# A change to a kernel

A Trainium2 kernel in raw Bass. Each change is traced through the code before it is run; then its result is given, and at the end why.

## The inputs

From the reference program:

~~~python
D_MODEL = 1024
BATCH = 1
SEQ = 256
DEPTH = 2
GRID_W = 64
CTX_LEN = 256
D_INNER = 2 * D_MODEL
SSD_WIDTH = D_INNER // 2
SSD_HEAD_DIM = 64
SSD_HEADS = SSD_WIDTH // SSD_HEAD_DIM
SSD_GROUPS = 2
SSD_STATE = 128
SSD_TAPS = 5
SSD_CHUNK = 128
CONF_WIDTH = D_INNER // 4
CONF_TAPS = 31
SC_WIDTH = D_INNER // 4
SC_TAPS = 3
D_FF = 2816
N_MOD = 9
MACARON_WEIGHT = 0.5
EPS = 1e-6
GN = SSD_GROUPS * SSD_STATE
XBC_WIDTH = SSD_WIDTH + 2 * GN
SSD_IN = XBC_WIDTH + 2 * SSD_HEADS
IN_WIDTH = SSD_IN + SSD_WIDTH + 2 * CONF_WIDTH + 3 * SC_WIDTH
kernel_name = "hybrid_ssd_conformer_shortconv_dit_block"
_drawn_inputs = setup_inputs
def setup_inputs(seed: int = 0) -> dict:
    key = jax.random.key(seed)
    ks = iter(jax.random.split(key, 32))
    nrm = lambda shape, s: jax.random.normal(next(ks), shape, jnp.float32) * s
    L = DEPTH
    dt0 = jnp.exp(jax.random.uniform(next(ks), (L, 2, SSD_HEADS), jnp.float32, np.log(1e-3), np.log(1e-1)))
    return {
        'x': nrm((BATCH, SEQ, D_MODEL), 1.0),
        'c': nrm((BATCH, D_MODEL), 1.0),
        'ctx': nrm((BATCH, CTX_LEN, D_MODEL), 1.0),
        'c_ctx': nrm((D_MODEL,), 1.0),
        'w_mod': nrm((L, D_MODEL, N_MOD * D_MODEL), D_MODEL ** -0.5),
        'b_mod': nrm((L, N_MOD * D_MODEL), 0.02),
        'norm_pre': 1.0 + nrm((L, 3, D_MODEL), 0.05),
        'norm_post': 1.0 + nrm((L, 3, D_MODEL), 0.05),
        'ffn_w_gate': nrm((L, 2, D_MODEL, D_FF), D_MODEL ** -0.5),
        'ffn_w_up': nrm((L, 2, D_MODEL, D_FF), D_MODEL ** -0.5),
        'ffn_w_down': nrm((L, 2, D_FF, D_MODEL), D_FF ** -0.5),
        'w_in': nrm((L, D_MODEL, IN_WIDTH), D_MODEL ** -0.5),
        'ssd_conv_w': nrm((L, SSD_TAPS, XBC_WIDTH), SSD_TAPS ** -0.5),
        'ssd_conv_b': nrm((L, XBC_WIDTH), 0.02),
        'ssd_dt_bias': dt0 + jnp.log(-jnp.expm1(-dt0)),
        'ssd_a_log': jnp.log(jax.random.uniform(next(ks), (L, 2, SSD_HEADS), jnp.float32, 1.0, 16.0)),
        'ssd_d': 1.0 + nrm((L, SSD_HEADS), 0.1),
        'ssd_norm': 1.0 + nrm((L, SSD_WIDTH), 0.05),
        'conf_conv_w': nrm((L, CONF_TAPS, CONF_WIDTH), CONF_TAPS ** -0.5),
        'conf_conv_b': nrm((L, CONF_WIDTH), 0.02),
        'conf_ln_g': 1.0 + nrm((L, CONF_WIDTH), 0.05),
        'conf_ln_b': nrm((L, CONF_WIDTH), 0.02),
        'sc_conv_w': nrm((L, SC_TAPS, SC_WIDTH), SC_TAPS ** -0.5),
        'sc_conv_b': nrm((L, SC_WIDTH), 0.02),
        'w_out': nrm((L, D_INNER, D_MODEL), D_INNER ** -0.5),
    }
def setup_inputs(seed=0):
    import zlib
    import numpy as np
    out = dict(_drawn_inputs(seed))
    spreads = {}
    factors = {'ssd_conv_b': 7.398,
     'ssd_d': 6.263,
     'ssd_norm': 3.129,
     'conf_conv_b': 8.0,
     'conf_ln_g': 5.852,
     'conf_ln_b': 35.163,
     'sc_conv_b': 7.854,
     'ctx': 4.19}
    for name, (base, spread) in spreads.items():
        noise = np.random.default_rng([zlib.crc32(name.encode()), seed]).standard_normal(out[name].shape)
        drawn = base * np.exp(spread * noise) if base else spread * noise
        out[name] = jnp.asarray(drawn.astype(out[name].dtype))
    for name, factor in factors.items():
        out[name] = (out[name] * factor).astype(out[name].dtype)
    return out
~~~

## The kernel

This version passes the check below. Parts that the changes do not touch are left out, as marked.

~~~python
from contextlib import ExitStack
import concourse.bass as bass
from concourse import mybir
F32 = mybir.dt.float32
F32R = mybir.dt.float32r
ALU = mybir.AluOpType
ACT = mybir.ActivationFunctionType
P = 128
CTX = 256
TOK = 512
TT = TOK // P
GRID = 64
# ... lines 13 to 17 left out
        self.sem, self.base, self.count = sem, 0, 0
    def inc(self, n=1):
        self.count += n
        return self.sem
    def at(self, k):
        return k + self.base if not isinstance(k, int) or k > 0 else self.base
# ... lines 24 to 34 left out
def r32(ap):
    return ap.bitcast(F32)
def panel_src(w, k0, kn, c0):
    return w[k0 * P:(k0 + kn) * P, bass.ds(c0, 2 * P)].rearrange("(k p) n -> p k n", p=P)
def load_panel(K, sp, slot, src, kn):
    sp.dma_start(K.raw[:, slot, 0:kn, :], src).then_inc(K.raw_full[slot].inc(16), 16)
def weight_hi(K, act, panel_k, slot, half, kn, nth):
    act.wait_ge(K.raw_full[slot].sem, K.raw_full[slot].landed(panel_k))
    act.wait_ge(K.half_done.sem, K.half_done.at(nth - 1))
    ins = K.nc.scalar.activation(K.wh[:, half, 0:kn, :], K.raw[:, slot, 0:kn, half * P:half * P + P],
                                 ACT.Copy)
    ins.then_inc(K.hi_done.inc(), 1)
# ... lines 47 to 52 stand in the diff
    act.wait_ge(K.raw_full[0].sem, K.raw_full[0].own())
    act.wait_ge(K.half_done.sem, K.half_done.own())
    for half in range(2):
        ins = K.nc.scalar.activation(K.wh[:, half, :, :], K.raw[:, 0, :, half * P:half * P + P], ACT.Copy)
        ins.then_inc(K.hi_done.inc(), 1)
def split_ahead_dve(K, dve):
    for half in range(2):
        dve.wait_ge(K.hi_done.sem, K.hi_done.own(1 - half))
        ins = K.nc.vector.tensor_tensor(K.wl[:, half, :, :], K.raw[:, 0, :, half * P:half * P + P],
                                        r32(K.wh[:, half, :, :]), ALU.subtract)
        ins.then_inc(K.lo_done.inc(), 1)
def product_half(K, pe, bank, half, kn, xh, xl, tok, first, last, nth, ready=None, after_k=None):
    t0, tn = tok
    pe.wait_ge(K.lo_done.sem, K.lo_done.at(nth + 1))
    for k in range(kn):
        if ready:
            pe.wait_ge(ready[0].sem, ready[0].at(ready[1] + k + 1))
        h, l = xh(k)[:, t0:t0 + tn], xl(k)[:, t0:t0 + tn]
        K.nc.tensor.matmul(bank[:, 0:tn], K.wh[:, half, k, :], h, start=first and k == 0, stop=False)
        K.nc.tensor.matmul(bank[:, 0:tn], K.wh[:, half, k, :], l, start=False, stop=False)
        ins = K.nc.tensor.matmul(bank[:, 0:tn], K.wl[:, half, k, :], h, start=False, stop=last and k == kn - 1)
        if after_k and k < kn - 1:
            after_k(k)
    ins.then_inc(K.half_done.inc(), 1)
def product_first_pair(K, pe, banks, uh, ul, tok):
    t0, tn = tok
    behind = 3
    pe.wait_ge(K.lo_done.sem, K.lo_done.at(2))
    for step in range(8 + behind):
        for half, k in ((0, step), (1, step - behind)):
# ... lines 83 to 97 left out
    ins = K.nc.scalar.activation(K.mod_split[:, 0], K.raw_mod[:, :, parity * P:parity * P + P], ACT.Copy)
# ... lines 99 to 101 left out
    ins = K.nc.vector.tensor_tensor(K.mod_split[:, 1], K.raw_mod[:, :, parity * P:parity * P + P],
                                    r32(K.mod_split[:, 0]), ALU.subtract)
# ... lines 104 to 113 left out
        ins = K.nc.tensor.matmul(out, cond, split[:, :, k, :], start=h == group_h and k == 0, stop=True, skip_group_check=True)
    ins.then_inc(K.mod_mm.inc(), 1)
def mod_rows_dve(K, dve, h, group):
# ... lines 117 to 122 left out
    K.nc.vector.tensor_tensor(rows, rows, parts[:, 1], ALU.add).then_inc(K.mod_row.inc(), 1)
# ... lines 124 to 127 left out
        ins = K.nc.tensor.transpose(K.bank[7][:, t * P:t * P + P], K.rows[:, t * P:t * P + P], K.ident[:, :])
    ins.then_inc(K.mod_fold.inc(), 1)
def mod_out_dve(K, dve, layer, q, panels, group):
# ... lines 131 to 133 left out
    bias = K.par[:, layer, 0, q:q + 2 * panels].rearrange("p (j t) -> p t j", t=2)
    for t in range(2):
        ins = K.nc.vector.tensor_tensor(out[:, t], turned[:, t, :, 0:2], bias[:, t].unsqueeze(2).to_broadcast([P, panels, 2]), ALU.add)
# ... lines 137 to 139 left out
        ins = K.nc.vector.tensor_tensor(out[:, t], out[:, t], turned[:, t, :, 2:4], ALU.add)
# ... lines 141 to 143 left out
        ins = K.nc.tensor.matmul(K.bank[5][:, t:t + 1], src[:, t * P:t * P + P], K.ones[:, 0:1],
                                 start=first and t == 0, stop=last, skip_group_check=True)
    ins.then_inc(K.stat_done.inc(), 1)
def pair_sums_dve(K, dve, squares, tok, i, nth):
    a, b = squares[:, 2 * i, 0:tok[1]], squares[:, 2 * i + 1, 0:tok[1]]
    dve.wait_ge(K.square_ready.sem, K.square_ready.at(8 * nth + 2 * i + 2))
    K.nc.vector.tensor_tensor(a, a, b, ALU.add).then_inc(K.pair_ready.inc(), 1)
def pair_sums_pe(K, pe, squares, tok, nth):
    for i in range(4):
        pe.wait_ge(K.pair_ready.sem, K.pair_ready.at(4 * nth + i + 1))
        sums_pe(K, pe, squares[:, 2 * i, :], tok, i == 0, i == 3)
def rstd_dve(K, dve, tok, width, stats, nth):
    n = tok[1] // P
    dve.wait_ge(K.stat_done.sem, K.stat_done.at(stats))
    ins = K.nc.vector.tensor_scalar(K.ms[:, 0:n], K.bank[5][:, 0:n], 1.0 / width, EPS, ALU.mult, ALU.add)
# ... lines 159 to 161 left out
    dve.wait_ge(K.rstd_ready.sem, K.rstd_ready.at(nth))
    ins = K.nc.vector.tensor_tensor(
        K.diag[:, 0:n, :], K.ident[:, :].unsqueeze(1).to_broadcast([P, n, P]),
        K.rstd[:, 0:n].unsqueeze(2).to_broadcast([P, n, P]), ALU.mult)
    ins.then_inc(K.diag_ready.inc(), 1)
def rstd_act(K, act, tok, nth):
    n = tok[1] // P
    act.wait_ge(K.ms_ready.sem, K.ms_ready.at(nth))
    K.nc.scalar.activation(K.rstd[:, 0:n], K.ms[:, 0:n], ACT.Sqrt).then_inc(K.rstd_ready.inc(), 1)
def rstd_pe(K, pe, tok, nth):
    n = tok[1]
    pe.wait_ge(K.diag_ready.sem, K.diag_ready.at(nth))
    ins = K.nc.tensor.matmul(K.bank[6][:, 0:n], K.ones[:, :],
                             K.diag[:, 0:n // P, :].rearrange("p t n -> p (t n)"), start=True, stop=True)
# ... lines 176 to 181 left out
        ins = K.nc.scalar.activation(squares[:, j, 0:tn], K.res[:, j, t0:t0 + tn], ACT.Square)
# ... lines 183 to 191 left out
def prenorm_act(K, act, layer, which, tok, un_buf, uh):
    t0, tn = tok
    for j in range(8):
        un = un_buf[:, j % 2, :]
        act.wait_ge(K.un_ready.sem, K.un_ready.at(j + 1))
        for s in range(2):
            if s * CTX >= t0:
                a = s * CTX - t0
                ins = K.nc.scalar.activation(un[:, a:a + CTX], un[:, a:a + CTX], ACT.Identity, scale=K.gain[:, j, s:s + 1],
                                             bias=K.mod[:, layer, 24 * which + j, s:s + 1])
# ... lines 202 to 204 left out
def prenorm_dve(K, dve, layer, which, tok, un_buf, uh, ul):
# ... lines 206 to 209 left out
        ins = nc.vector.tensor_tensor(un_buf[:, j % 2, 0:tn], K.res[:, j, t0:t0 + tn], K.bank[6][:, 0:tn], ALU.mult)
        ins.then_inc(K.un_ready.inc(), 1)
    scale = K.mod[:, layer, 8 * (3 * which + 1):8 * (3 * which + 2), :]
    nc.vector.tensor_scalar(K.gain[:, :, :], scale, 1.0, None, ALU.add).then_inc(K.dve_step.inc(), 1)
    dve.wait_ge(K.dve_step.sem, K.dve_step.own())
    g = K.par[:, layer, 0, 72 + 8 * which:80 + 8 * which].unsqueeze(2).to_broadcast([P, 8, 2])
    nc.vector.tensor_tensor(K.gain[:, :, :], K.gain[:, :, :], g, ALU.mult).then_inc(K.dve_step.inc(), 1)
# ... lines 217 to 222 left out
        ins = nc.vector.tensor_tensor(ul[:, j, t0:t0 + tn], un_buf[:, j % 2, 0:tn], r32(uh[:, j, t0:t0 + tn]), ALU.subtract)
        ins.then_inc(K.ul_ready.inc(), 1)
def post_gain_dve(K, dve, layer, which, weight):
# ... lines 226 to 228 left out
    nc.vector.tensor_scalar(K.pgain[:, :, :], gate, weight, None, ALU.mult).then_inc(K.dve_step.inc(), 1)
    dve.wait_ge(K.dve_step.sem, K.dve_step.own())
    g = K.par[:, layer, 0, 96 + 8 * which:104 + 8 * which].unsqueeze(2).to_broadcast([P, 8, 2])
    nc.vector.tensor_tensor(K.pgain[:, :, :], K.pgain[:, :, :], g, ALU.mult).then_inc(K.pgain_ready.inc(), 1)
# ... lines 233 to 242 left out
def post_tile_dve(K, dve, j, tok):
# ... lines 244 to 246 left out
    total, more = K.sq[:, 0, 0:tok[1]], K.sq[:, 1, 0:tok[1]]
    K.nc.vector.tensor_tensor(total, total, more, ALU.add).then_inc(K.sq_added.inc(), 1)
POOL_TILES = 5
def residual_dve(K, dve, tok, y, stats, nth, norm_follows, norms_before):
    t0, tn = tok
    def normed(tiles):
        for j in tiles:
            K.nc.vector.tensor_tensor(y[:, j, 0:tn], y[:, j, 0:tn], K.bank[6][:, 0:tn], ALU.mult).then_inc(K.yr_ready.inc(), 1)
    def add(tiles):
# ... lines 256 to 264 left out
    dve.wait_ge(K.rb_ready.sem, K.rb_ready.at(nth))
# ... lines 266 to 277 left out
        ins = K.nc.gpsimd.tensor_tensor(K.res[:, j, t0:t0 + tn], K.res[:, j, t0:t0 + tn], y[:, j, 0:tn], ALU.add)
# ... lines 279 to 286 left out
        ins = K.nc.scalar.activation(y[:, j, 0:tn], K.res[:, j, t0:t0 + tn], ACT.Square)
# ... lines 288 to 295 left out
class OutProduct:
    def __init__(self, K, w, parts, order, xh, xl, tok, xtok, y, halves, panels, stats, norms, norm_follows, gain, mods=0,
                 mod_h=0, mod_layer=0, mod_q=0):
        self.K, self.w, self.parts, self.xh, self.xl, self.tok, self.xtok, self.y = K, w, parts, xh, xl, tok, xtok, y
# ... lines 300 to 306 left out
        self.first = [p == min(q for q in range(len(order)) if order[q][0] == order[p][0]) for p in range(len(order))]
        self.last = [p == max(q for q in range(len(order)) if order[q][0] == order[p][0]) for p in range(len(order))]
    def src(self, p):
        pair, part = self.order[p]
        return panel_src(self.w, self.kstart[part], self.parts[part], 2 * P * pair), self.parts[part]
    def sp(self, sp, following):
        K = self.K
        for p in range(self.n_panels):
            if p < self.mods // 2:
                load_mod(K, sp, K.w_mod[self.mod_layer], self.mod_q + 2 * p, self.mod_h // 2 + p)
            if p + 2 < self.n_panels:
                src, kn = self.src(p + 2)
            elif p + 2 - self.n_panels < len(following):
                src, kn = following[p + 2 - self.n_panels]
# ... lines 321 to 325 left out
        K, n = self.K, 0
# ... lines 327 to 352 left out
        K = self.K
# ... lines 354 to 370 left out
        K = self.K
# ... lines 372 to 392 left out
def feed_forward(K, layer, which, tok, mod_layer, mod_q, mods_loop, mods_down, following):
# ... lines 394 to 400 left out
    with ExitStack() as mem:
# ... lines 402 to 421 left out
        def _(sp):
            def next_panels(i, gate, up):
                sp.wait_ge(K.lo_done.sem, K.lo_done.at(4 * i + 2))
# ... lines 425 to 427 left out
                sp.wait_ge(K.lo_done.sem, K.lo_done.at(4 * i + 4))
# ... lines 429 to 543 left out
CHUNKS = 2
class ScanPlan:
    def __init__(self, last):
# ... lines 547 to 552 stand in the diff
        return u % 2, 2 * seq + n // 8 % CHUNKS, 4 * (u // 2)
    def unit_steps(self):
        steps, at = [], 0
        for seq in self.seqs:
            at += CHUNKS + 1 + len(self.states[seq])
            for c in range(CHUNKS if self.with_y[seq] else 0):
# ... lines 559 to 562 left out
    def prev(seq, c, d):
        first = c == 0 if d == 0 else c == 1
# ... lines 565 to 567 left out
XBC_T, Z_T, GRP_T = 12, 8, 4
# ... lines 569 to 573 left out
HALVES = [(kind, 2 * pair + half) for kind, pair in
# ... lines 575 to 581 left out
NH = len(HALVES)
FIRST_VALUE = [HALVES.index(("value", t)) for t in range(0, GRP_T, 2)]
XBC_AT = HALVES.index(("xbc", 0))
DT_AT = 6
SCAN_AT = XBC_AT + XBC_T + 2
TAPS_XBC, TAPS_DT, TAPS_SCAN = (1, 1), (8, 8), (3, 3)
SCAN_LEAD = 2
Z_AT = HALVES.index(("z", 0))
# ... lines 590 to 599 left out
DECAYS = 4
def mix_in(K, M, layer, last, following):
    nc = K.nc
    plan = ScanPlan(last)
    part = LATENT if last else FULL
    p0, pn = part
    steps_per_half = 2 if last else 4
    with ExitStack() as mem:
        def sb(name, shape, dt=F32):
            return mem.enter_context(nc.sbuf_tensor(f"{name}_{layer}", shape, dt))
# ... lines 610 to 612 left out
        spc = sb("sc_pad_ctx", [P, 2, CTX + 2])
        spx = sb("sc_pad_x", [P, 2, TOK - CTX + 2 * GRID])
        gate = sb("gate", [P, 2, TOK])
        with ExitStack() as early:
            def sb_early(name, shape, dt=F32):
                return early.enter_context(nc.sbuf_tensor(f"{name}_{layer}", shape, dt))
# ... lines 619 to 636 left out
        btm = sb("b_tm", [P, CHUNKS, 2 * P])
# ... lines 638 to 647 left out
        fm = lambda tile, t: M.xbc[:, tile, t * P:t * P + P]
        state = {"init": init, "mid": mid}
        @block.sync
        def _(sp):
            src = K.w_in[layer][:, DT0:DT0 + 32].rearrange("(k p) n -> p k n", p=P)
            sp.dma_start(wdt[:, :, :], src).then_inc(K.dtw_in.inc(16), 16)
            steps = plan.unit_steps()
            asked = 0
            for p in range(NH // 2):
                panel = w_in_panel(K, layer, p + 2) if p + 2 < NH // 2 else following[p + 2 - NH // 2]
                sp.wait_ge(K.lo_done.sem, K.lo_done.at(2 * p + 2))
                load_panel(K, sp, p % 2, *panel)
                if 2 * p == DT_AT + 8:
                    sp.wait_ge(K.cumt_out.sem, K.cumt_out.at(1))
                    sp.dma_start(cum_rows[:, :], cumt[:, :]).then_inc(K.cumt_saved.inc(16), 16)
                    sp.wait_ge(K.cumt_saved.sem, K.cumt_saved.at(16))
                done = steps_per_half * (2 * p + 2 - SCAN_AT) if 2 * p + 2 < Z_AT else len(steps) + steps[-1]
                while 2 * p >= DT_AT + 8 and asked < len(steps) and (asked < DECAYS or steps[asked - DECAYS] < done):
                    d, t, h = plan.unit(asked)
# ... lines 667 to 670 left out
                    slot = asked % DECAYS
                    sp.dma_start(e[:, slot, :, :].rearrange("p h l -> p (h l)"), rows).then_inc(K.decay_in[slot].inc(16), 16)
                    asked += 1
        @block.gpsimd
# ... lines 675 to 682 stand in the diff
                    pool.wait_ge(K.xd_ready.sem, K.xd_ready.at(4 * turns))
                    pool.wait_ge(K.state_mm.sem, K.state_mm.at(states))
                    for g in range(2):
                        heads = slice(GH * g, GH * g + GH)
# ... lines 687 to 692 stand in the diff
                pe.wait_ge(K.cum_read.sem, K.cum_read.at(1))
                pe.wait_ge(K.xbc_out.sem, K.xbc_out.at(XBC_T))
                turns = states = units = offs = gs = 0
                for seq in plan.seqs:
                    for c in range(CHUNKS):
                        t = 2 * seq + c
# ... lines 699 to 712 left out
                    pe.wait_ge(K.b_ready.sem, K.b_ready.at(turns))
                    for c, d in plan.states[seq]:
# ... lines 715 to 721 stand in the diff
                        yield
                    pe.wait_ge(K.st_ready.sem, K.st_ready.at(states))
                    if not plan.with_y[seq]:
                        continue
                    pe.wait_ge(K.xd_ready.sem, K.xd_ready.at(4 * turns))
                    for c in range(CHUNKS):
                        t = 2 * seq + c
                        entering = [d for d in range(2) if plan.prev(seq, c, d)]
# ... lines 730 to 771 left out
            def scan_step(k):
                if k % 2 == 0 and k // 2 < steps_per_half:
                    next(scan, None)
            for n, (kind, tile) in enumerate(HALVES):
# ... lines 776 to 779 left out
                if n == Z_AT:
                    for _ in scan:
                        pass
                if n == 0:
                    product_first_pair(K, pe, K.bank, uh, ul, part)
                elif n > 1:
                    product_half(K, pe, K.bank[n % 2], n % 2, 8, lambda k: uh[:, k, :], lambda k: ul[:, k, :],
                                 FULL if kind == "xbc" else part, True, True, n, None,
                                 scan_step if SCAN_AT <= n < Z_AT else None)
                if n == DT_AT - 1:
                    pe.wait_ge(K.dtw_ready.sem, K.dtw_ready.at(1))
                    for k in range(8):
                        for x, w in ((uh, wdh), (ul, wdh), (uh, wdl)):
                            ins = nc.tensor.matmul(K.bank[4][0:32, :], w[:, k, :], x[:, k, :],
                                                   start=k == 0 and w is wdh and x is uh, stop=k == 7 and w is wdl)
# ... lines 795 to 822 left out
        def _(act):
            flat = lambda ap: ap.rearrange("p t d h -> p (t d h)")
            def scan_steps():
                turns = units = 0
                for seq in plan.seqs:
                    yield
                    for c in range(CHUNKS):
                        act.wait_ge(K.b_turned.sem, K.b_turned.at(turns + 1))
                        nc.scalar.activation(btm[:, c, :], K.bank[7][:, 0:2 * P], ACT.Copy).then_inc(K.b_ready.inc(), 1)
# ... lines 832 to 836 left out
                    for c in range(CHUNKS):
                        t = 2 * seq + c
                        yield
                        for u in range(8):
                            slot = (units + u) % DECAYS
                            rows_in = K.decay_in[slot]
                            act.wait_ge(rows_in.sem, rows_in.landed((units + u) // DECAYS + 1))
                            for i in range(4):
                                h = 4 * (u // 2) + i
                                ins = nc.scalar.activation(e[:, slot, i, :], e[:, slot, i, :], ACT.Relu, scale=-1.0,
                                                           bias=cum[:, u % 2, t, h:h + 1])
                            ins.then_inc(K.act_step.inc(), 1)
                            act.wait_ge(K.act_step.sem, K.act_step.own())
                            nc.scalar.activation(e[:, slot, :, :], e[:, slot, :, :], ACT.Exp, scale=-1.0).then_inc(K.e_ready.inc(), 1)
# ... lines 851 to 856 left out
            for n in range(NH + 2):
# ... lines 858 to 862 left out
                if n >= 2:
# ... lines 864 to 877 left out
                    elif kind == "xbc":
# ... lines 879 to 881 left out
                        nc.scalar.activation(acc[:, tile % 2, :], bank[:, :], ACT.Identity, scale=par[:, 2, 24 + tile:25 + tile],
                                             bias=par[:, 2, 60 + tile:61 + tile])
# ... lines 884 to 886 left out
                if XBC_AT + 3 <= n < XBC_AT + XBC_T + 3:
                    tile = n - 3 - XBC_AT
                    act.wait_ge(K.xbc_conv.sem, K.xbc_conv.at(tile + 1))
                    nc.scalar.activation(M.xbc[:, tile, :], acc[:, tile % 2, :], ACT.Silu).then_inc(K.xbc_out.inc(), 1)
# ... lines 891 to 927 left out
        def _(dve):
            V = nc.vector
            flat = lambda ap: ap.rearrange("p t d h -> p (t d h)")
            def scan_steps():
                dve.wait_ge(K.xbc_out.sem, K.xbc_out.at(XBC_T))
                turns = states = units = offs = gs = 0
                for seq in plan.seqs:
# ... lines 935 to 945 left out
                    for c, d in plan.states[seq]:
                        prev = plan.prev(seq, c, d)
                        target = mid if (c == 0) == (d == 0) else init
                        if prev:
                            dve.wait_ge(K.decay_ready.sem, K.decay_ready.at(1))
                            dve.wait_ge(K.st_ready.sem, K.st_ready.own())
                            ins = V.tensor_tensor(target[:, d, :, :], state[prev][:, d, :, :], bh(etot[:, 2 * seq + c, d, :], HEADS), ALU.mult)
                            ins.then_inc(K.dve_step.inc(), 1)
                            dve.wait_ge(K.dve_step.sem, K.dve_step.own())
# ... lines 955 to 961 stand in the diff
                    if not plan.with_y[seq]:
                        continue
                    for c in range(CHUNKS):
                        t = 2 * seq + c
                        entering = [d for d in range(2) if plan.prev(seq, c, d)]
                        def gated(g):
                            dve.wait_ge(K.y_turned.sem, K.y_turned.at(gs + g + 1))
                            for i in range(4):
                                ins = V.scalar_tensor_tensor(fm(4 * g + i, t), fm(4 * g + i, t), K.dskip[:, layer, 4 * g + i:4 * g + i + 1],
                                                             K.bank[7][:, i * P:i * P + P], ALU.mult, ALU.add)
                            ins.then_inc(K.g_ready.inc(), 1)
                        def within(g):
# ... lines 974 to 977 left out
                            V.tensor_tensor(y, y, K.bank[4 + g][:, :], ALU.add).then_inc(K.ytm_ready.inc(), 1)
# ... lines 979 to 985 left out
                        for u in range(8):
# ... lines 987 to 992 left out
                            if u // 2 % 2 < len(entering) and u % 2 == 1:
                                d = entering[u // 2 % 2]
                                y = ytm[:, GH * g:GH * g + GH, :]
                                first = u // 2 % 2 == 0
# ... lines 997 to 1002 left out
                                if not first:
                                    dve.wait_ge(K.off_used.sem, K.off_used.own())
                                    V.tensor_tensor(y, y, tmp[:, :, :], ALU.add).then_inc(K.dve_step.inc(), 1)
# ... lines 1006 to 1013 left out
                        units += 8
                        gs += 2
# ... lines 1016 to 1027 stand in the diff
                for t in (2 * pair, 2 * pair + 1):
# ... lines 1029 to 1034 stand in the diff
            conv = [(pair, k) for pair in range(GRP_T // 2) for k in range(CONF_TAPS)]
            def conf_next(n):
                if conv and n > FIRST_VALUE[conv[0][0]] + 2:
                    pair, k = conv.pop(0)
                    if k == 0:
# ... lines 1040 to 1046 stand in the diff
                    ins = nc.vector.tensor_tensor(wdl[:, :, :], wdt[:, :, :], r32(wdh[:, :, :]), ALU.subtract)
                    ins.then_inc(K.dtw_ready.inc(), 1)
                    dve.wait_ge(K.pads_zero.sem, K.pads_zero.at(4))
                if n >= 2:
# ... lines 1051 to 1057 left out
                    if kind in ("value", "sc_h"):
                        dve.wait_ge(K.act_read.sem, K.act_read.at(reads(n - 4, "act")))
                        g = gate[:, tile % 2, :]
                        if kind == "value":
                            rows = cpad[:, tile % 2]
                            src, g = (v[:, 0:pn].rearrange("p (r c) -> p r c", c=GRID) for v in (bank, g))
# ... lines 1064 to 1069 left out
                            ins = nc.vector.tensor_tensor(rows[:, p0 // GRID:, CONF_HALO:CONF_HALO + GRID], src, g, ALU.mult)
                        else:
                            if not last:
                                ins = nc.vector.tensor_tensor(spc[:, tile % 2, 1:1 + CTX], bank[:, 0:CTX], g[:, 0:CTX], ALU.mult)
                                ins.then_inc(K.dve_step.inc(), 1)
                            ins = nc.vector.tensor_tensor(spx[:, tile % 2, GRID:GRID + CTX], bank[:, CTX - p0:TOK - p0],
                                                          g[:, CTX - p0:TOK - p0], ALU.mult)
                        ins.then_inc(K.dve_read.inc(), 1)
                    elif kind == "sc_b":
# ... lines 1079 to 1086 stand in the diff
                        ins.then_inc(K.dve_read.inc(), 1)
                if n == DT_AT + 2:
                    dve.wait_ge(K.dt_raw.sem, K.dt_raw.at(1))
                    bias = K.dtb[:, layer, :].unsqueeze(1).to_broadcast([P, TT, 32])
                    ins = nc.vector.tensor_tensor(M.dt[:, :, :], K.bank[4][:, 0:P].rearrange("p (t h) -> p t h", t=TT), bias, ALU.add)
                    ins.then_inc(K.dt_out.inc(), 1)
                if n == DT_AT + 3:
                    dve.wait_ge(K.dt_out.sem, K.dt_out.own())
                    raw = M.dt[:, :, :].rearrange("p t h -> p (t h)")
                    V.scalar_tensor_tensor(flat(t_abs[:]), raw, -1.0, raw, ALU.mult, ALU.max).then_inc(K.dt_abs.inc(), 1)
                    dve.wait_ge(K.dt_exp.sem, K.dt_exp.at(1))
                    V.tensor_scalar(flat(t_u[:]), flat(t_e[:]), 1.0, None, ALU.add).then_inc(K.dt_u.inc(), 1)
                    dve.wait_ge(K.dt_u.sem, K.dt_u.own())
                    V.tensor_scalar(flat(t_d[:]), flat(t_u[:]), -1.0, None, ALU.add).then_inc(K.dve_step.inc(), 1)
                    dve.wait_ge(K.dve_step.sem, K.dve_step.own())
                    V.tensor_scalar(flat(t_z[:]), flat(t_d[:]), 0.0, None, ALU.is_equal).then_inc(K.dve_step.inc(), 1)
                    dve.wait_ge(K.dve_step.sem, K.dve_step.own())
                    V.tensor_tensor(flat(t_d[:]), flat(t_d[:]), flat(t_z[:]), ALU.add).then_inc(K.dve_step.inc(), 1)
                    dve.wait_ge(K.dve_step.sem, K.dve_step.own())
                    V.reciprocal(flat(t_d[:]), flat(t_d[:])).then_inc(K.dve_step.inc(), 1)
                    dve.wait_ge(K.dve_step.sem, K.dve_step.own())
                    V.tensor_tensor(flat(t_d[:]), flat(t_d[:]), flat(t_e[:]), ALU.mult).then_inc(K.dve_step.inc(), 1)
                    dve.wait_ge(K.dve_step.sem, K.dve_step.own())
                    dve.wait_ge(K.dt_ln.sem, K.dt_ln.at(1))
                    V.tensor_tensor(flat(t_ln[:]), flat(t_ln[:]), flat(t_d[:]), ALU.mult).then_inc(K.dve_step.inc(), 1)
                    dve.wait_ge(K.dve_step.sem, K.dve_step.own())
                    V.tensor_tensor(flat(t_z[:]), flat(t_z[:]), flat(t_e[:]), ALU.mult).then_inc(K.dve_step.inc(), 1)
                    dve.wait_ge(K.dve_step.sem, K.dve_step.own())
                    V.tensor_tensor(flat(t_ln[:]), flat(t_ln[:]), flat(t_z[:]), ALU.add).then_inc(K.dve_step.inc(), 1)
# ... lines 1116 to 1123 left out
                if n == DT_AT + 5:
                    dve.wait_ge(K.cum_ready.sem, K.cum_ready.at(1))
                    V.tensor_copy(flat(cum[:]), K.bank[4][:, 0:P]).then_inc(K.dve_step.inc(), 1)
                    dve.wait_ge(K.dve_step.sem, K.dve_step.own())
                    V.tensor_copy(flat(tot[:]), K.bank[4][:, P:2 * P]).then_inc(K.dve_step.inc(), 1)
# ... lines 1129 to 1152 left out
                if n >= 2 and HALVES[n - 2][0] == "z":
# ... lines 1154 to 1157 left out
                    V.tensor_tensor(y, y, gate[:, tile % 2, 0:pn], ALU.mult).then_inc(K.z_used.inc(), 1)
# ... lines 1159 to 1178 left out
def mix_out(K, M, layer, last, following):
    nc = K.nc
    tok = LATENT if last else FULL
    t0, tn = tok
    with ExitStack() as mem:
        def sb(name, shape, dt=F32):
            return mem.enter_context(nc.sbuf_tensor(f"{name}_{layer}", shape, dt))
        xh, xl = sb("out_xh", [P, 16, TOK], F32R), sb("out_xl", [P, 16, TOK], F32R)
# ... lines 1187 to 1207 left out
        def _(act):
            for i in range(8):
                nc.scalar.activation(xh[:, 8 + i, t0:t0 + tn], conv(i), ACT.Copy).then_inc(K.xh_ready.inc(), 1)
# ... lines 1211 to 1225 left out
        def _(dve):
            def normed(j):
                z = M.xbc[:, j, t0:t0 + tn]
                nc.vector.tensor_tensor(z, z, K.bank[6][:, 0:tn], ALU.mult).then_inc(K.yn_ready.inc(), 1)
# ... lines 1230 to 1252 left out
def mixer(K, layer, last, following):
    nc = K.nc
    M = Kern()
    with ExitStack() as mem:
        def sb(name, shape, dt=F32):
            return mem.enter_context(nc.sbuf_tensor(f"{name}_{layer}", shape, dt))
        M.xbc = sb("xbc", [P, XBC_T, TOK])
        M.yc, M.ys = sb("yc", [P, GRP_T, TOK]), sb("ys", [P, GRP_T, TOK])
        M.dt = sb("dt_raw", [P, TT, 32])
# ... lines 1262 to 1266 left out
    I = K.inputs
# ... lines 1268 to 1283 left out
def opening(K, following):
    nc, I = K.nc, K.inputs
    L = K.layers
    with ExitStack() as mem:
# ... lines 1288 to 1292 left out
        K.rows = mem.enter_context(nc.sbuf_tensor("mod_rows", [P, 2 * P], F32))
        block = mem.enter_context(nc.Block(no_gpsimd_drain=True))
        x_tiles = [I["ctx"][0, t * P:(t + 1) * P, :] for t in range(2)] + [I["x"][0, t * P:(t + 1) * P, :] for t in range(2)]
# ... lines 1296 to 1300 left out
        def _(sp):
            sp.dma_start(cr[0:8, :], I["c_ctx"].rearrange("(a p) -> a p", p=P)).then_inc(K.cond_in.inc(16), 16)
            sp.dma_start(cr[8:16, :], I["c"][0].rearrange("(a p) -> a p", p=P)).then_inc(K.cond_in.inc(16), 16)
            for pack, row, src in param_rows(K, 0)[1::2]:
                sp.dma_start(pr[row:row + src.shape[0], pack, :], src).then_inc(K.params_in.inc(16), 16)
            for n in range(2):
                load_panel(K, sp, n, panel_src(K.w_mod[0], 0, 8, 2 * P * n), 8)
            for n in range(6):
                src = panel_src(K.w_mod[0], 0, 8, 2 * P * (n + 2))
                sp.dma_start(stage[:, n, :, :], src).then_inc(K.stage_full[n].inc(16), 16)
            for layer in range(1, L):
                for pack, row, src in param_rows(K, layer):
                    dst = pr[row:row + src.shape[0], layer * PACKS + pack, :]
                    sp.dma_start(dst, src).then_inc(K.params_late.inc(16), 16)
# ... lines 1315 to 1320 left out
            for slot, panel in enumerate(following):
                sp.wait_ge(K.mod_lo.sem, K.mod_lo.at(2 + 2 * slot))
                load_panel(K, sp, slot, *panel)
        @block.gpsimd
        def _(pool):
# ... lines 1326 to 1337 left out
            for d, (step, mult) in enumerate((([[1, P]], -1), (line, 1))):
                select(K.tri[:, d, :], step, 0, mult, ALU.is_ge, 0.0, n).then_inc(K.const_step.inc(), 1)
# ... lines 1340 to 1377 left out
        def _(act):
# ... lines 1379 to 1391 left out
            for pack, row, src in param_rows(K, 0)[0::2]:
                act.dma_start(pr[row:row + src.shape[0], pack, :], src).then_inc(K.params_in.inc(16), 16)
# ... lines 1394 to 1462 left out
def hybrid_block(nc, inputs, out):
    K = Kern()
    K.nc, K.inputs, K.out = nc, inputs, out
    K.layers = inputs["w_mod"].shape[0]
    K.d_ff = inputs["ffn_w_gate"].shape[3]
    K.w_mod, K.w_gate, K.w_up, K.w_down = (inputs[n] for n in ("w_mod", "ffn_w_gate", "ffn_w_up", "ffn_w_down"))
    K.w_in, K.w_out = inputs["w_in"], inputs["w_out"]
    assert inputs["w_mod"].shape[1] == 8 * P and K.d_ff % (2 * P) == 0 and 16 * P < K.d_ff <= 24 * P
    L = K.layers
    with ExitStack() as ctx:
        def sb(name, shape, dt=F32):
            return ctx.enter_context(nc.sbuf_tensor(name, shape, dt))
        K.signals = []
        def signal(name):
            K.signals.append(Signal(ctx.enter_context(nc.semaphore(name))))
            return K.signals[-1]
        K.a_exp = signal("a_exp")
        K.act_read = signal("act_read")
        K.act_step = signal("act_step")
        K.b_ready = signal("b_ready")
        K.b_turned = signal("b_turned")
        K.cb_mm = signal("cb_mm")
        K.cb_ready = signal("cb_ready")
        K.cent_ready = signal("cent_ready")
        K.cond_in = signal("cond_in")
        K.cond_ready = signal("cond_ready")
        K.const_step = signal("const_step")
        K.conv_done = signal("conv_done")
        K.cum_read = signal("cum_read")
        K.cum_ready = signal("cum_ready")
        K.decay_ready = signal("decay_ready")
        K.diag_ready = signal("diag_ready")
        K.cumt_mm = signal("cumt_mm")
        K.cumt_out = signal("cumt_out")
        K.cumt_saved = signal("cumt_saved")
        K.decay_in = [signal(f"decay_in{n}") for n in range(DECAYS)]
        K.dt_abs = signal("dt_abs")
        K.dt_exp = signal("dt_exp")
        K.dt_ln = signal("dt_ln")
        K.dt_out = signal("dt_out")
        K.dt_mm = signal("dt_mm")
        K.dt_rows = signal("dt_rows")
        K.dt_raw = signal("dt_raw")
        K.dt_ready = signal("dt_ready")
        K.dt_u = signal("dt_u")
        K.dtw_hi = signal("dtw_hi")
        K.dtw_in = signal("dtw_in")
        K.dtw_ready = signal("dtw_ready")
        K.dve_read = signal("dve_read")
        K.dve_step = signal("dve_step")
        K.e_ready = signal("e_ready")
        K.g_ready = signal("g_ready")
        K.half_done = signal("half_done")
        K.hh_done = signal("hh_done")
        K.hi_done = signal("hi_done")
        K.hl_done = signal("hl_done")
        K.ln_ready = signal("ln_ready")
        K.lo_done = signal("lo_done")
        K.m_ready = signal("m_ready")
        K.mean_ready = signal("mean_ready")
        K.mod_evac = signal("mod_evac")
        K.mod_fold = signal("mod_fold")
        K.mod_hi_done = signal("mod_hi_done")
        K.mod_lo = signal("mod_lo")
        K.mod_mm = signal("mod_mm")
        K.mod_row = signal("mod_row")
        K.mod_row_hi = signal("mod_row_hi")
        K.ms_ready = signal("ms_ready")
        K.off_mm = signal("off_mm")
# ... lines 1532 to 1596 left out
        for layer in range(L):
            last = layer == L - 1
# ... lines 1599 to 1621 left out
~~~

## The check

Each version is built for the chip and then run in the instruction-level simulator with its race detector on. The run must end, and the outputs must be finite and agree with the reference within bounds. A version can fail by a data race, a semaphore race, a deadlock, NaN or inf, wrong values, a read of memory that it has not written, or a refusal by the build. The simulator fills memory that was never written with NaN and refuses most reads of bytes that still belong to an earlier tile.

## Change 1, to the kernel above

~~~diff
--- before.py
+++ after.py
@@ -47,6 +47,11 @@
 def weight_lo(K, dve, slot, half, kn, nth):
     dve.wait_ge(K.hi_done.sem, K.hi_done.at(nth + 1))
     ins = K.nc.vector.tensor_tensor(K.wl[:, half, 0:kn, :], K.raw[:, slot, 0:kn, half * P:half * P + P],
+                                    r32(K.wh[:, half, 0:kn, :]), ALU.subtract)
+    ins.then_inc(K.lo_done.inc(), 1)
+def weight_lo_pool(K, pool, slot, half, kn, nth):
+    pool.wait_ge(K.hi_done.sem, K.hi_done.at(nth + 1))
+    ins = K.nc.gpsimd.tensor_tensor(K.wl[:, half, 0:kn, :], K.raw[:, slot, 0:kn, half * P:half * P + P],
                                     r32(K.wh[:, half, 0:kn, :]), ALU.subtract)
     ins.then_inc(K.lo_done.inc(), 1)
 def split_ahead_act(K, act):
@@ -547,6 +552,7 @@
         self.seqs = (0, 1)
         self.with_y = {0: not last, 1: True}
         self.states = {0: [(0, 0), (1, 0), (1, 1), (0, 1)], 1: [(0, 0), (1, 1)]}
+        self.lo_on_dve = tuple(range(SCAN_AT + 1, SCAN_AT + 9)) if last else (SCAN_AT + 1, SCAN_AT + 2, SCAN_AT + 8, SCAN_AT + 9)
     def unit(self, n):
         seq = [s for s in self.seqs if self.with_y[s]][n // (8 * CHUNKS)]
         u = n % 8
@@ -675,8 +681,15 @@
         def _(pool):
             for pad in (cpad, spc, spx, bpad):
                 nc.gpsimd.memset(pad[:], 0.0).then_inc(K.pads_zero.inc(), 1)
+            for n in range(2, SCAN_AT + 1):
+                if n not in plan.lo_on_dve:
+                    weight_lo_pool(K, pool, n // 2 % 2, n % 2, 8, n)
             turns = states = 0
             for seq in plan.seqs:
+                if seq:
+                    for n in range(SCAN_AT + 1, plan.lo_on_dve[-1]):
+                        if n not in plan.lo_on_dve:
+                            weight_lo_pool(K, pool, n // 2 % 2, n % 2, 8, n)
                 turns += CHUNKS
                 for c, d in plan.states[seq]:
                     pool.wait_ge(K.decay_ready.sem, K.decay_ready.at(1))
@@ -687,6 +700,8 @@
                         ins = nc.gpsimd.tensor_tensor(xw[:, heads, :], xd[:, c, d, heads, :], bh(dec[:, 2 * seq + c, d, heads], GH), ALU.mult)
                         ins.then_inc(K.xw_ready.inc(), 1)
                     states += 1
+            for n in range(plan.lo_on_dve[-1] + 1, NH):
+                weight_lo_pool(K, pool, n // 2 % 2, n % 2, 8, n)
         @block.tensor
         def _(pe):
             def scan_steps():
@@ -715,7 +730,7 @@
                         pe.wait_ge(K.st_ready.sem, K.st_ready.at(states))
                         for g in range(2):
                             pe.wait_ge(K.xw_ready.sem, K.xw_ready.at(2 * states + g + 1))
-                            ins = nc.tensor.matmul(K.bank[2 + g][:, :], btm[:, c, g * P:g * P + P],
+                            ins = nc.tensor.matmul(K.bank[4 + g][:, :], btm[:, c, g * P:g * P + P],
                                                    xw[:, GH * g:GH * g + GH, :].rearrange("p h n -> p (h n)"), start=True, stop=True)
                         ins.then_inc(K.state_mm.inc(), 1)
                         states += 1
@@ -955,7 +970,7 @@
                         dve.wait_ge(K.state_mm.sem, K.state_mm.at(states + 1))
                         for g in range(2):
                             half = target[:, d, GH * g:GH * g + GH, :].rearrange("p h n -> p (h n)")
-                            ins = V.tensor_tensor(half, half, K.bank[2 + g][:, :], ALU.add) if prev else V.tensor_copy(half, K.bank[2 + g][:, :])
+                            ins = V.tensor_tensor(half, half, K.bank[4 + g][:, :], ALU.add) if prev else V.tensor_copy(half, K.bank[4 + g][:, :])
                         ins.then_inc(K.st_ready.inc(), 1)
                         states += 1
                         yield
@@ -1016,12 +1031,12 @@
             scan = scan_steps()
             def taps(tensors, steps, signal=None):
                 for k in steps:
-                    for i, (out, src, weights, bias) in enumerate(tensors):
+                    for i, (out, total, src, weights, bias) in enumerate(tensors):
                         if k == 0:
-                            ins = nc.vector.tensor_scalar(out, src(k), weights(k), bias, ALU.mult, ALU.add)
+                            ins = nc.vector.tensor_scalar(total, src(k), weights(k), bias, ALU.mult, ALU.add)
                         else:
                             dve.wait_ge(K.dve_step.sem, K.dve_step.own(len(tensors) - 1 - (i if signal else 0)))
-                            ins = nc.vector.scalar_tensor_tensor(out, src(k), weights(k), out, ALU.mult, ALU.add)
+                            ins = nc.vector.scalar_tensor_tensor(out if signal else total, src(k), weights(k), total, ALU.mult, ALU.add)
                         ins.then_inc((signal or K.dve_step).inc(), 1)
             def conf_taps(pair, k):
                 tensors = []
@@ -1029,6 +1044,7 @@
                     weights = lambda k, t=t: par[:, 1, 4 * k + t:4 * k + t + 1]
                     bias = par[:, 2, 72 + t:73 + t]
                     tensors.append((conf[:, t, p0:p0 + pn].rearrange("p (r c) -> p r c", c=GRID),
+                                    K.bank[2 + t % 2][:, 0:pn].rearrange("p (r c) -> p r c", c=GRID),
                                     lambda k, t=t: cpad[:, t % 2, p0 // GRID:, k:k + GRID], weights, bias))
                 taps(tensors, [k], K.conv_done if k == CONF_TAPS - 1 else None)
             prenorm_dve(K, dve, layer, 1, FULL, acc, uh, ul)
@@ -1040,7 +1056,7 @@
                         dve.wait_ge(K.dve_read.sem, K.dve_read.own())
                     conf_taps(pair, k)
             for n in range(NH + 2):
-                if 2 <= n < NH:
+                if n in plan.lo_on_dve:
                     weight_lo(K, dve, n // 2 % 2, n % 2, 8, n)
                 if n == 2:
                     dve.wait_ge(K.dtw_hi.sem, K.dtw_hi.at(1))
@@ -1079,8 +1095,8 @@
                         j, buf = tile, tile % 2
                         dve.wait_ge(K.dve_read.sem, K.dve_read.own())
                         weights, bias = lambda k: par[:, 2, 84 + 4 * k + j:85 + 4 * k + j], par[:, 2, 96 + j:97 + j]
-                        ctx = (M.ys[:, j, 0:CTX], lambda k: spc[:, buf, k:k + CTX], weights, bias)
-                        lat = (M.ys[:, j, CTX:TOK], lambda k: spx[:, buf, k * GRID:k * GRID + CTX], weights, bias)
+                        ctx = (M.ys[:, j, 0:CTX], M.ys[:, j, 0:CTX], lambda k: spc[:, buf, k:k + CTX], weights, bias)
+                        lat = (M.ys[:, j, CTX:TOK], M.ys[:, j, CTX:TOK], lambda k: spx[:, buf, k * GRID:k * GRID + CTX], weights, bias)
                         taps([lat] if last else [ctx, lat], range(SC_TAPS))
                         dve.wait_ge(K.dve_step.sem, K.dve_step.own())
                         ins = nc.vector.tensor_tensor(M.ys[:, j, p0:p0 + pn], M.ys[:, j, p0:p0 + pn], bank[:, 0:pn], ALU.mult)
~~~

### Trace

1. The hunks in order.
- `weight_lo_pool`: the subtract of `weight_lo` issued on GpSimd. It reads `K.raw` and `K.wh`, writes `K.wl`, waits on `hi_done` and increments `lo_done`.
- `lo_on_dve`: SCAN_AT+1..SCAN_AT+8 for the last layer, and SCAN_AT+{1,2,8,9} otherwise.
- Pool block: three loops of `weight_lo_pool`, placed before the scan, between seq 0 and seq 1, and after the scan.
- PE state matmul: output moves from `bank[2+g]` to `bank[4+g]`.
- DVE state update: reads `bank[4+g]`.
- `taps`: a new `total` operand holds the running sum, and `out` is written only when `signal` is set.
- `conf_taps`: `total` is PSUM `bank[2 + t % 2]`.
- DVE main loop: `weight_lo` only for n in `lo_on_dve`.
- sc taps: `total` is the same slice as `out`.

2. Is every half still split once? Write S for SCAN_AT. Pool covers 2..S. For layer 0, DVE covers S+1, S+2, S+8, S+9, the middle Pool loop `range(S+1, S+9)` leaves S+3..S+7, and the final loop covers S+10..NH-1. For the last layer, DVE covers S+1..S+8, the middle loop is empty, and the final loop starts at S+9. IN_WIDTH less the 32 dt columns is 5120, so NH = 40. Each n in 2..39 gives one increment, and the totals of `lo_done` are unchanged.

3. Are the Pool operands legal? `K.raw`, `K.wh` and `K.wl` are SBUF, so the GpSimd ban on PSUM is not touched. The allocation of `K.wl` is left out. It feeds a matmul beside `K.wh`, which is read through `r32`, so it is probably float32r. The Trainium skill does not say whether GpSimd may write that type. This stays an open build risk.

4. `lo_done` now has two producing engines inside one block. The waits on it are, beside `product_first_pair`'s `at(2)`, `pe.wait_ge(K.lo_done.sem, K.lo_done.at(nth + 1))` and `sp.wait_ge(K.lo_done.sem, K.lo_done.at(2 * p + 2))`. Can the increment for half n+1 land before the one for half n?
- `weight_lo*(n)` waits `hi_done.at(n + 1)`, which is `weight_hi(n)`.
- `weight_hi(n)` waits `half_done.at(nth - 1)`, which is n-1 products, so the product of half n-2 is complete.
- The product of n-2 waited `lo_done.at(n - 1)`, which covers lo(n-2) as long as the increments come in order.
- So lo(n) follows lo(n-2) as long as they do. Nothing in this chain puts lo(n) after lo(n-1). That order came from the single DVE queue.

5. The first handover, n = S on Pool and n = S+1 on DVE. Before either, the count stands at base+S.
- Pool lo(S) needs hi(S).
- DVE lo(S+1) needs hi(S+1), which needs `half_done.at(S)`, the product of S-1, and that needs only lo(S-1).
- The product of S waits `lo_done.at(S + 1)` and means lo(S). An increment from DVE lo(S+1) meets the same value.

6. Does another wait on DVE close this? `weight_lo` is the first statement of loop trip S+1, so only trips up to S stand before it. Those trips handle half n-2, that is halves up to S-2, through waits on products no later than S-2. With S = XBC_AT+14, the product of S-2 needs lo(S-2) only. The DVE scan waits `xbc_out.at(XBC_T)`, which ACT raises at n = XBC_AT+14 = S for tile 11, a half from before S. The scan stepping lines on DVE are left out. PE steps its scan only inside `product_half` for n ≥ S, after the very wait in question, so a DVE wait on those steps would be ordered behind `at(S+1)` and would not name Pool's increment independently. No printed line orders lo(S+1) after lo(S).

7. The panel load. hi(S+1) also needs its panel. That panel is p = (S+1)//2, loaded after `lo_done.at(2(p-2)+2)`, a count of at most S-1. It adds no order on lo(S).

8. The other handovers also put adjacent halves on two engines. In layer 0, DVE lo(S+2) is followed by Pool lo(S+3). Pool reaches it after its seq 0 loop, whose last wait is `state_mm.at(3)`. PE produces that state inside some product, and whether this product is S+2 or later depends on left-out yields. Pool lo(S+7) then DVE lo(S+8) is ordered by nothing printed. DVE lo(S+9) then Pool lo(S+10) is the fourth. The block start is closed: Pool lo(2) needs hi(2), which needs `half_done.at(1)`, behind `product_first_pair`'s wait `at(2)` on both split-ahead increments.

9. What follows from a swapped order: PE passes `at(S+1)` on DVE's increment and reads `K.wl[:, S%2]` while Pool still writes it. In a typical run Pool starts a whole product earlier and finishes first, but the wait itself can be met by either of two unordered increments. The fault lies in the semaphore.

10. Deadlock through Pool's program order? Pool finishes lo(S) before it waits on `xd_ready`, and the scan on PE starts inside product S. In layer 0, product S+3 needs Pool past seq 0's fourth `xw`. With 4 steps per half, products S..S+2 give 12 steps, and `unit_steps` puts the turns and states at 2+1+4 = 7 steps. The final loop needs seq 1's states by S+9: about 7+16+5 = 28 steps against 40 available. For the last layer, 12 steps are needed against 2×9 = 18. The counts fit.

11. State matmuls in `bank[4+g]`. Each waits `st_ready.at(states)`, so the DVE read of the previous state is complete. The dt and cum uses of bank 4 are behind `cum_read.at(1)` and `xbc_out.at(XBC_T)` at the scan start. The `within` reads of `bank[4+g]` from seq 0 against seq 1's first state matmul depend on the waits in lines 699 to 712 and 730 to 771, which are left out.

12. Conv sums in banks 2 and 3. At k = 0 `tensor_scalar` writes `total` in fp32 before any read. Later taps have one PSUM tensor input, `total`, with `src` in SBUF, which is legal on VectorE. A row of 512 fp32 fills one bank exactly. The `dve_step.own(...)` waits order the chain as before, and k = 30 writes `conf` with `conv_done`. Whether the left-out scan lines or `product_first_pair` still use banks 2 and 3 while conv runs cannot be seen. For sc taps `signal` is None and `total` equals `out`, so the result is the same.

13. Weighing. The printed lines show one definite fault: `lo_done` is a single counter raised from Pool and DVE, with adjacent halves ordered by nothing at the handover S to S+1. It arises in layer 0's mixer on every schedule, since it is a lack of ordering. A refusal of the float32r output on GpSimd would come earlier but rests on nothing printed. Bank conflicts on 2 to 5 are only possible and depend on unseen lines. The forecast is a semaphore race on `lo_done`.

Verdict before the run: it fails with a semaphore race (chance of passing: 24 in 100).

### Result

The version failed with a semaphore race.

~~~text
SemaphoreRace: DVE (I-6513) increments semaphore 144:lo_done from 87 to 88 and is not ordered after PE (I-4730)'s wait for it >= 87, which can be met by Pool (I-4144) (incremented it to 87) and also by this update: on hardware the wait may pass after either.
~~~

## Trying a fix

Steps 4, 5 and 9 found it: Pool's increment to 87 and DVE's to 88 are, likely, halves S and S+1, and either can meet PE's wait for 87. Each split must wait for its predecessor's count; both producers need that, since step 8's handovers run both ways.

~~~diff
--- before.py
+++ after.py
@@ -52,4 +52,5 @@
 def weight_lo_pool(K, pool, slot, half, kn, nth):
     pool.wait_ge(K.hi_done.sem, K.hi_done.at(nth + 1))
+    pool.wait_ge(K.lo_done.sem, K.lo_done.at(nth))
     ins = K.nc.gpsimd.tensor_tensor(K.wl[:, half, 0:kn, :], K.raw[:, slot, 0:kn, half * P:half * P + P],
                                     r32(K.wh[:, half, 0:kn, :]), ALU.subtract)
@@ -1058,4 +1059,5 @@
             for n in range(NH + 2):
                 if n in plan.lo_on_dve:
+                    dve.wait_ge(K.lo_done.sem, K.lo_done.at(n))
                     weight_lo(K, dve, n // 2 % 2, n % 2, 8, n)
                 if n == 2:
~~~

Half n raises `lo_done` to base+n+1 only after base+n has been reached, so every increment follows all those that an earlier wait counted, at all handovers. The new waits point only to earlier halves, and Pool reaches none of them before scan work that those halves need, so no cycle appears. Left-out readers of banks 2 to 5 could still hide a second fault, which is the main risk left. Chance of passing: 77 in 100.

The patched version passed the check.

The run confirms that the ordered increments end the race and hide no second fault in the simulator; the patched version was not run on a chip. The patch is a cure, and gives up the overlap of low splits across Pool and DVE. "Each split must wait for its predecessor's count" is too wide: only a handover can lack order, and same-engine splits had their queue. Waits at the handovers alone would be a narrower patch (not run).

## Why change 1 failed

An increment that a wait did not count is safe when it is ordered after that wait, or after the increments that the wait counted; here DVE's increment was neither. DVE's single queue gave the second order before the change.

A chip is exposed: the Trainium skill, "Trainium Architecture — The Big Picture", says engines synchronize only through semaphores. If DVE finished first, PE would read `K.wl` while Pool writes it (not run).

The trace in hindsight. Steps 4 and 5 decided it, with the right cause.

Step 6 has two false clauses. The first: a DVE wait behind `at(S+1)` "would not name Pool's increment independently". Ordering DVE's increment after PE's wait would have closed the first handover, whatever the new wait names. The second: PE does not step its scan only inside `product_half`, since `for _ in scan` at `n == Z_AT` also steps it; this does not touch the first handover.

The counts hold: NH = 5120/128 = 40 in step 2, and the scan-step counts 12, 40 and 18 in step 10. Steps 6, 8, 10, 11 and 12 rested partly on left-out lines, and 28 was an estimate.

The build accepted Pool's write of `K.wl` (step 3). The patched version keeps banks 2 to 5 and the Pool order, so steps 10 to 12 close in the simulator only.

To carry over. When some increments of a counting semaphore move to a second engine, check each handover where a wait counts the earlier increment and not the later one: the later producer's increment must be ordered after the earlier one, or after that wait. A wait for count n+1 names item n only while such an order holds.
